# A change to a kernel

A Trainium2 kernel in Tile. Each change is traced through the code before it is run; then its result is given, and at the end why.

## The inputs

From the reference program:

~~~python
D_MODEL = 2048
BATCH = 1
SEQ = 512
DEPTH = 1
DEC_BATCH = 8
DEC_SEQ = 16
PAST_LEN = 256
CHUNK = 64
MIX_WIDTH = D_MODEL
CONV_WIDTH = MIX_WIDTH // 2
CONV_KERNEL = 31
CONV_STATE = CONV_KERNEL - 1
HG_WIDTH = MIX_WIDTH - CONV_WIDTH
HG_HEAD_DIM = 128
HG_HEADS = HG_WIDTH // HG_HEAD_DIM
HG_BLOCK = CHUNK // 4
D_FF = ((8 * D_MODEL + 767) // 768) * 256
IN_COLS = 2 * CONV_WIDTH + 4 * HG_WIDTH
SPLITS = [CONV_WIDTH, 2 * CONV_WIDTH, 2 * CONV_WIDTH + HG_WIDTH,
          2 * CONV_WIDTH + 2 * HG_WIDTH, 2 * CONV_WIDTH + 3 * HG_WIDTH]
ALPHA = (2.0 * DEPTH) ** 0.25
BETA = (8.0 * DEPTH) ** -0.25
LN_EPS = 1e-5
kernel_name = "hymba_conformer_hgrn2_stream_step"
_first_inputs = setup_inputs
_narrow_inputs = setup_inputs
~~~

The reference program's inputs, by name, type and shape:

~~~text
x_prompt: float32 [1, 512, 2048]
x_sample: float32 [8, 16, 2048]
cache_conv: float32 [1, 8, 30, 1024]
state_hgrn: float32 [1, 8, 8, 128, 128]
w_in: float32 [1, 2048, 6144]
b_in: float32 [1, 6144]
w_dw: float32 [1, 31, 1024]
b_dw: float32 [1, 1024]
conv_norm_g: float32 [1, 1024]
conv_norm_b: float32 [1, 1024]
hg_lower_bounds: float32 [2, 1024]
hg_norm_g: float32 [1, 128]
w_out: float32 [1, 2048, 2048]
ln1_g: float32 [1, 2048]
ln1_b: float32 [1, 2048]
w_gate: float32 [1, 2048, 5632]
w_up: float32 [1, 2048, 5632]
w_down: float32 [1, 5632, 2048]
ln2_g: float32 [1, 2048]
ln2_b: float32 [1, 2048]
~~~

## The kernel

This version passes the check below. Parts that the changes do not touch are left out, as marked.

~~~python
from collections import deque
from contextlib import ExitStack
import numpy as np
import concourse.bass as bass
import concourse.tile as tile
from concourse import mybir
from concourse._compat import with_exitstack
F32 = mybir.dt.float32
F32R = mybir.dt.float32r
U8 = mybir.dt.uint8
AF = mybir.ActivationFunctionType
ALU = mybir.AluOpType
AX = mybir.AxisListType
PSUM = bass.MemoryType.PSUM
P = 128
D = 2048
KD = D // P
NTOK = 640
TH = NTOK // 2
SEQ = 512
NB = 8
LB = 16
CW = 1024
CT = CW // P
TAPS = 31
HIST = TAPS - 1
HEADS = 8
DFF = 5632
FT = DFF // P
QUADS = FT // 2
PAIRS_OUT = KD // 2
DOWN = (1, 2, 6, 7, 4, 5, 3)
EARLY = 20
ALPHA = 2.0 ** 0.25
EPS = 1e-5
DEFER = 4
NORM_AT = 6
PRODUCTS = ((1, 2), (6, 7), (5, 3), (4,))
STORED = ((4,), (6, 7), (5, 3))
BUDGET = 2.5
PER_TRANSFER = 84
SHARE = 0.8
SPARE = 1.8
MIXERS = "c0 c1 h0 c2 h1 c3 c4 h2 c5 h3 c6 c7 h4 h5 h6 h7".split()
LEVELS = (2, 4, 8, 16, 32, 64)
C_BIN = 0
C_WDW = C_BIN + 48
C_BDW = C_WDW + CT * TAPS
C_CNG = C_BDW + CT
C_CNB = C_CNG + CT
C_LB = C_CNB + CT
C_NG = C_LB + 2 * HEADS
# ... lines 53 to 56 left out
NPAR = C_L2B + KD
M_ID = 0
M_ONES = M_ID + P
M_PAIRS = M_ONES + P
M_STREAM = M_PAIRS + P
NCON = M_STREAM + NB
@with_exitstack
def kernel_body(ctx, tc, xT, cacheT, s_in, w_in, w_out, w_last, w_gate, w_up, w_down,
                               params, consts, masks, yT, conv_p, hg_p, conv_s, hg_s):
    nc = tc.nc
    vec, act, pool, pe = nc.vector, nc.scalar, nc.gpsimd, nc.tensor
    cp = ctx.enter_context(tc.tile_pool(name="cp", bufs=1))
    wp = ctx.enter_context(tc.tile_pool(name="wp", bufs=3))
    xp = ctx.enter_context(tc.tile_pool(name="xp", bufs=1))
    tp = ctx.enter_context(tc.tile_pool(name="tp", bufs=4))
    sp = ctx.enter_context(tc.tile_pool(name="sp", bufs=2))
    dp = ctx.enter_context(tc.tile_pool(name="dp", bufs=1, space=bass.MemoryType.DRAM))
    pg = ctx.enter_context(tc.tile_pool(name="pg", bufs=2, space=PSUM))
    ph = ctx.enter_context(tc.tile_pool(name="ph", bufs=2, space=PSUM))
    def psg():
        return pg.tile([P, 2, 512], F32, tag="g", name="psg")
    def psd():
        return ph.tile([P, 2, 512], F32, tag="h", name="psd")
    def psh():
        return ph.tile([P, 1024], F32, tag="h", name="psh")
    def tmp(shape=(P, NTOK)):
        return tp.tile(list(shape), F32, tag="tmp", name="tmp")
    ctx.enter_context(tc.manual_schedule(engines={mybir.EngineType.PE, mybir.EngineType.DVE, mybir.EngineType.Activation}))
    mixer = ExitStack()
    hp = mixer.enter_context(tc.tile_pool(name="hp", bufs=1))
    par = cp.tile([P, NPAR], F32, name="par")
    con = cp.tile([P, NCON], F32, name="con")
    msk = cp.tile([P, len(LEVELS), P // 2], U8, name="msk")
    def col(i):
        return par[:, i:i + 1]
# ... lines 92 to 95 left out
    eps = cp.tile([P, 1], F32, name="eps")
    vec.memset(eps, EPS)
    warm = cp.tile([P, 1], F32, name="warm")
    def load_constants():
        nc.sync.dma_start(par, params)
        nc.sync.dma_start(con, consts)
        mraw = hp.tile([P, len(LEVELS), P // 2], F32, tag="s0", name="mraw")
        nc.sync.dma_start(mraw, masks)
        pool.tensor_copy(msk, mraw)
    lanes = []
    fillers = deque()
# ... lines 107 to 124 left out
    def fill():
        try:
            return next(fillers[0])
        except StopIteration:
            fillers.popleft()
            return 0.0
    def finish(g):
        for _ in g:
            pass
    def part(src, hi, lo, lows=None):
        act.copy(hi, src)
        low = lambda: vec.tensor_tensor(lo, src, hi.bitcast(F32), op=ALU.subtract)
        lows.append(low) if lows is not None else low()
    def columns(w, n=4):
        hi, lo = w
        return [(hi[:, P * q:P * (q + 1)], lo[:, P * q:P * (q + 1)]) for q in range(n)]
# ... lines 141 to 145 left out
    def take(ahead=None):
        if ahead is None:
            ahead = len(rings) - 1
        while (feed or sources) and len(ready) <= ahead:
# ... lines 150 to 153 left out
            hi, lo = (rings[0].tile([P, 512], F32R, tag=tag, name=tag, bufs=3 if rings[0] is wp else 1)[:, :n]
# ... lines 155 to 163 left out
    def settle():
        while lows:
            lows.popleft()()
    def feed_weights(*srcs, offset=2500):
        raws = []
        def width(src):
            return src.shape[-1] * (src.shape[1] if len(src.shape) == 3 else 1)
        def raw():
            if not raws:
                with tc.high_priority(offset=offset):
                    t = wp.tile([P, 1024], F32, tag="raw", name="raw")
# ... lines 175 to 187 left out
    def split(kt, half, src, lows=None):
        t = xp.tile([P, 2, TH], F32R, tag=f"x{kt}_{half}", name="x")
        part(src, t[:, 0], t[:, 1], lows)
        return t[:, 0], t[:, 1]
    background = deque()
    since = [0]
    def mac(out, w, x, start, stop):
        since[0] += 3 * len(x)
        if since[0] >= PER_TRANSFER and background:
            since[0] = 0
            background.popleft()()
        for ps, (xh, xl) in zip(out, x):
            pe.matmul(ps, w[0], xh, start=start, stop=False)
            pe.matmul(ps, w[0], xl, start=False, stop=False)
        for ps, (xh, xl) in zip(out, x):
            pe.matmul(ps, w[1], xh, start=False, stop=stop)
    def gemm(xs, out, done, each=None):
        for u in range(4):
            ws = take()
            for q in range(4):
                kt = 4 * u + q
                mac(out, ws[q], xs[kt], kt == 0, kt == KD - 1)
            tick()
            settle()
            if u == 3:
                credit[0] -= done() or 0.0
            if each:
                each(u)
    xs = {}
    def load_x(kt):
        t = tmp()
        with tc.high_priority(offset=5000):
            nc.sync.dma_start(t, xT[:, kt])
        xs[kt] = [split(kt, h, t[:, TH * h:TH * (h + 1)]) for h in range(2)]
# ... lines 222 to 239 left out
    lbt = cp.tile([P, 5 * HEADS], F32, name="lbt")
    lm, e0, e1, lb, oml = (lbt[:, HEADS * i:HEADS * (i + 1)] for i in range(5))
    def lower_bounds():
        l0, l1 = par[:, C_LB:C_LB + HEADS], par[:, C_LB + HEADS:C_LB + 2 * HEADS]
        vec.tensor_tensor(lm, l0, l1, op=ALU.max)
        vec.tensor_tensor(e0, l0, lm, op=ALU.subtract)
        vec.tensor_tensor(e1, l1, lm, op=ALU.subtract)
        act.activation(e0, e0, AF.Exp)
        act.activation(e1, e1, AF.Exp)
        vec.tensor_tensor(e1, e0, e1, op=ALU.add)
        vec.reciprocal(e1, e1)
        vec.tensor_tensor(lb, e0, e1, op=ALU.mult)
        vec.tensor_scalar(oml, lb, -1.0, 1.0, op0=ALU.mult, op1=ALU.add)
    def log_rsqrt(dst, v):
        act.activation(dst, v, AF.Ln)
        yield 0.0
        act.activation(dst, dst, AF.Exp, scale=-0.5)
    def newton(dst, v, scr):
        vec.tensor_tensor(scr, dst, dst, op=ALU.mult)
        vec.scalar_tensor_tensor(scr, scr, -0.5, v, op0=ALU.mult, op1=ALU.mult)
        vec.scalar_tensor_tensor(dst, scr, 1.5, dst, op0=ALU.add, op1=ALU.mult)
    def both(ps):
        return ps[:, :, :TH]
    def by_half(t):
        return t.rearrange("p (h n) -> p h n", h=2)
    HALF = QUADS * P
    s_d = {i: [dp.tile([P, HALF], F32, name=f"s{i}_{p}") for p in range(PAIRS_OUT)] for i in (5, 7, 6, 3)}
    def quarter_of(p, r, c):
        return w_down[2 * p + r, :, HALF * c:HALF * (c + 1)]
    def weight_sums():
        for terms in (lambda p: [(5, quarter_of(p, 1, 0), quarter_of(p, 1, 1)),
                                 (7, quarter_of(p, 0, 0), quarter_of(p, 1, 0))],
                      lambda p: [(6, s_d[5][p], quarter_of(p, 0, 0))],
                      lambda p: [(3, s_d[6][p], quarter_of(p, 0, 1))]):
            for p in range(PAIRS_OUT):
                for i, *two in terms(p):
                    for j in range(2):
                        out, x, y = (t[:, HALF // 2 * j:HALF // 2 * (j + 1)] for t in (s_d[i][p], *two))
                        background.append(lambda out=out, x=x, y=y: (act.dma_start(out, x),
                                                                     pool.dma_start(out, y, accum_op=ALU.add)))
    mixed = {}
    def new_mixed(i):
        if i % 2 == 0:
            mixed[i // 2, "pair"] = xp.tile([P, 2, NTOK], F32, tag=f"mx{i // 2}", name="mx")
        mixed[i] = mixed[i // 2, "pair"][:, i % 2]
        return mixed[i]
    def conv_tile(c):
# ... lines 287 to 289 left out
        u = hp.tile([P, HIST + SEQ], F32, tag="u", name="u", bufs=2)
        us = hp.tile([P, NB, HIST + LB], F32, tag="us", name="us", bufs=2)
# ... lines 292 to 295 left out
        def streams(ap):
            return ap.rearrange("p (b l) -> p b l", b=NB)
        def gate():
            act.activation(by_half(cv), both(pb), AF.Sigmoid, bias=col(C_BIN + CT + c))
        def glu():
            for out, a, g in ((u[:, HIST:HIST + TH], pa[:, 0, :TH], cv[:, :TH]),
                              (u[:, HIST + TH:], pa[:, 1, :SEQ - TH], cv[:, TH:SEQ]),
                              (us[:, :, HIST:], streams(pa[:, 1, SEQ - TH:TH]), streams(cv[:, SEQ:]))):
                vec.scalar_tensor_tensor(out, a, col(C_BIN + c), g, op0=ALU.add, op1=ALU.mult)
            st = tmp((P, HIST * (NB + 1)))
            pool.tensor_copy(st[:, :HIST], u[:, SEQ:])
            pool.tensor_copy(streams(st[:, HIST:]), us[:, :, LB:])
            pool.dma_start(conv_p[c], st[:, :HIST])
            pool.dma_start(conv_s[c], st[:, HIST:])
            fillers.append(conv_taps(c, u, us))
            return 1.0
# ... lines 312 to 334 left out
    csum = sp.tile([P, NTOK], F32, tag="sums", name="csum")
    def conv_sum(c):
        if c == 1:
            vec.tensor_tensor(csum, mixed[0], mixed[1], op=ALU.add)
        elif c > 1:
            vec.tensor_tensor(csum, csum, mixed[c], op=ALU.add)
    def mean_of(t, out, n):
        for i in range(0, n, TH):
            j = i // TH
            pe.matmul(out[:, 512 * j:512 * j + TH], ones, t[:, i:i + TH], start=True, stop=True)
    def conv_norm():
# ... lines 346 to 348 left out
        mv, *spare = [sp.tile([P, NTOK], F32, tag=tag, name="cn") for tag in ("xr", "xr", "sums")]
# ... lines 350 to 378 left out
    def by_half_ps(ps):
        return ps.rearrange("p (h n) -> p h n", h=2)[:, :, :TH]
    qm = hp.tile([P, NB, P], F32, name="qm")
    pool.memset(qm, 0.0)
    def silu_from(ps, dst, bias):
        sg = tmp()
        act.activation(by_half(sg), both(ps), AF.Sigmoid, bias=bias)
        vec.scalar_tensor_tensor(by_half(dst), both(ps), bias, by_half(sg), op0=ALU.add, op1=ALU.mult)
    def wide(tag):
        return sp.tile([P, NTOK], F32, tag=tag, name=tag, bufs=1)
    def blk(t, c):
        return t[:, P * c:P * (c + 1)]
    def chunks(t, n):
        return t[:, :P * n].rearrange("p (c t) -> p c t", t=P)
    def transposed(src, dst=None):
        ps = psh()
        for c in range(5):
            pe.transpose(blk(ps, c), blk(src, c), ident)
        if dst is not None:
            act.copy(dst, ps[:, :NTOK])
        return ps
    def head(h, each=None):
        nt = 2 * CT + h
        f, k, q, late = wide("a0"), wide("a1"), wide("a2"), {}
        def out():
            ps = psg()
            return ps, [ps[:, 0, :TH], ps[:, 1, :TH]]
        def forget():
            sf = tmp()
            act.activation(by_half(sf), both(pf), AF.Sigmoid, bias=col(C_BIN + nt + HEADS))
            vec.tensor_scalar(f, sf, oml[:, h:h + 1], lb[:, h:h + 1], op0=ALU.mult, op1=ALU.add)
            vec.tensor_scalar(k, f, -1.0, 1.0, op0=ALU.mult, op1=ALU.add)
            return 0.8
        def query():
            silu_from(pq, q, col(C_BIN + nt))
            lanes.append(recurrence(h, f, k, q, late))
            return 0.8
        def value():
            late["v"] = wide("a4")
            act.activation(by_half(late["v"]), both(pi), AF.Identity, bias=col(C_BIN + nt + 2 * HEADS))
        def output_gate():
            late["g"] = wide("a7")
            silu_from(pgt, late["g"], col(C_BIN + nt + 3 * HEADS))
            return 0.8
# ... lines 423 to 430 left out
    def recurrence(h, f, k, q, late):
        s0 = hp.tile([P, NB, P], F32, tag="s0", name="s0")
        pool.dma_start(s0, s_in[:, h].rearrange("b k v -> k b v"))
        a = wide("a3")
        def upper(t, c, m):
            return blk(t, c).rearrange("p (b two m) -> p b two m", two=2, m=m)[:, :, 1]
        ps = psh()
        for c in range(5):
            even = blk(q, c).rearrange("p (b two) -> p b two", two=2)[:, :, 0]
            pe.matmul(blk(ps, c)[:, :P // 2], blk(k, c), even, start=True, stop=True)
        fv, kv, qv = (t.rearrange("p (b two) -> p b two", two=2) for t in (f, k, q))
        vec.tensor_tensor(kv[:, :, 0:1], kv[:, :, 0:1], fv[:, :, 1:2], op=ALU.mult)
        yield -0.5
        for c in range(5):
            odd = blk(q, c).rearrange("p (b two) -> p b two", two=2)[:, :, 1]
            pe.matmul(blk(ps, c)[:, P // 2:], blk(k, c), odd, start=True, stop=True)
        by_pair = a.rearrange("p (c b two) -> p c two b", two=2, b=P // 2)
        for two in range(2):
# ... lines 449 to 451 left out
        tt = hp.tile([P, NTOK], F32, tag="tt", name="tt")
# ... lines 453 to 457 left out
        yield 0.9
        vt, kt = wide("a6"), wide("a5")
        for i, m in enumerate(LEVELS):
            if m == 16:
                transposed(late["v"], vt)
            nblk = 5 if m < LB else 4
            n = P * nblk
            ps = psh()
            for c in range(nblk):
                pe.matmul(ps[:, P // 2 * c:P // 2 * (c + 1)], blk(k, c), upper(q, c, m), start=True, stop=True)
            by_block = {"m": m, "b": P // (2 * m)}
            vec.copy_predicated(
# ... lines 470 to 477 left out
            vec.tensor_tensor(qv, qv, tv[:, :, 0:1].to_broadcast([P, nb, m]), op=ALU.mult)
            t2 = tt[:, off:off + nb]
            off += nb
            vec.tensor_tensor(t2.unsqueeze(2), tv[:, :, 0:1], tv[:, :, 1:2], op=ALU.mult)
            if m == 8:
                t16 = t2
                pool.tensor_copy(stream_blocks(qm), q[:, SEQ:].rearrange("p (b l) -> p b l", b=NB))
            t = t2
            yield 0.3
        t128 = t
        vms = []
        for g in range(2):
            vm = tmp((P, 4, P))
            vec.tensor_tensor(vm, blk(vt, 4).unsqueeze(1).to_broadcast([P, 4, P]),
                               smask[:, 4 * g:4 * g + 4].unsqueeze(2).to_broadcast([P, 4, P]), op=ALU.mult)
# ... lines 493 to 496 left out
        for c in range(4):
            pe.matmul(blk(pk, c), blk(kt, c), blk(vt, c), start=True, stop=True)
        st = hp.tile([P, 4, P], F32, tag="st", name="st")
        vec.tensor_copy(st[:, 0], blk(pk, 0))
        for c in range(1, 4):
            vec.scalar_tensor_tensor(st[:, c], st[:, c - 1], t128[:, c:c + 1], blk(pk, c),
                                     op0=ALU.mult, op1=ALU.add)
        pool.dma_start(hg_p[h], st[:, 3])
        for g in range(2):
            pe.matmul(pks[:, 512 * g:512 * (g + 1)], blk(kt, 4), vms[g], start=True, stop=True)
        yield -1.4
        po = psh()
        for c in range(5):
            pe.matmul(blk(po, c), blk(a, c), blk(vt, c), start=True, stop=c == 0)
            if 0 < c < 4:
                pe.matmul(blk(po, c), blk(q, c), st[:, c - 1], start=False, stop=True)
        for b in range(NB):
            pe.matmul(blk(po, 4), qm[:, b], s0[:, b], start=False, stop=b == NB - 1)
        for b in range(NB):
            vec.scalar_tensor_tensor(s0[:, b], s0[:, b], t16[:, 32 + b:33 + b], blk(pks, b),
                                     op0=ALU.mult, op1=ALU.add)
        pool.dma_start(hg_s[:, h].rearrange("b k v -> k b v"), s0)
        sq = tmp()
        act.activation(sq, po[:, :NTOK], AF.Square)
        yield -1.5
        sm = hp.tile([P, 3, 5], F32, tag="sm", name="sm", bufs=2)
# ... lines 523 to 528 left out
        newton(rs, ms, sc)
        on = tmp()
        vec.tensor_tensor(chunks(on, 5), chunks(po, 5), rs.unsqueeze(2).to_broadcast([P, 5, P]), op=ALU.mult)
        yield 1.2
# ... lines 533 to 536 left out
    def stream_blocks(t):
        base = t[:, 0, :LB]
        return bass.AP(base.tensor, base.offset, [list(base.ap[0]), [P + LB, NB], [1, LB]])
    ms = {kt: [None, None] for kt in range(KD)}
    def split_mixed(kt, h):
        ms[kt][h] = split(kt, h, mixed[kt][:, TH * h:TH * (h + 1)])
    def split_early(u):
        for kt in range(4 * u, min(4 * u + 4, KD - 1)):
            split_mixed(kt, 0)
        if u == 0:
            raw = wp.tile([P, 1024], F32, tag="raw", name="raw")
            nc.sync.dma_start(raw[:, :DEFER * P], w_last)
            last_w.extend(hp.tile([P, HIST + SEQ], F32R, tag="u", name="wl", bufs=2) for _ in range(2))
            part(raw[:, :DEFER * P], *(t[:, :DEFER * P] for t in last_w))
    last_w = []
    def split_second():
        for kt in range(KD - 1):
            split_mixed(kt, 1)
            yield 0.8
    for u in range(4):
        feed_weights(*(w_in[n][:, u // 2, 512 * (u % 2):512 * (u % 2 + 1)] for n in (0, CT)), offset=5000)
    for job in MIXERS[1:]:
        i = int(job[1])
        tiles = (CT + i, i) if job[0] == "c" else [2 * CT + HEADS * g + i for g in (1, 0, 2, 3)]
        for n in tiles:
            for u in range(2):
                feed_weights(w_in[n][:, u])
    for h in range(2):
        for n in range(KD):
            for u in range(2):
                feed_weights(w_out[n][:, u, :1024 - P * (u == 1 and h == 0 and n < DEFER)])
    products = [((w_gate, w_up)[i % 2][i // 2], i < EARLY) for i in range(2 * QUADS)]
    for wq, _ in products[:EARLY]:
        for s in range(2):
# ... lines 571 to 573 left out
    for job in MIXERS[1:]:
        i = int(job[1])
        if job[0] == "h":
            if i == NORM_AT:
                while fillers:
                    fill()
                lanes.append(conv_norm())
            head(i, split_early if i == HEADS - 1 else None)
            continue
        while taps_done[0] < i - 1:
            fill()
        conv_tile(i)
    fillers.append(split_second())
    res = {}
    hs = {kt: [None, None] for kt in range(KD)}
    def half(t, h):
        return t[:, TH * h:TH * (h + 1)]
    def res_pair(p, h):
        return res[p][:, :, TH * h:TH * (h + 1)]
    def pair_tmp():
        return tmp((P, 2, TH))
    def accumulate(sums, t, first):
        if first:
            vec.tensor_copy(sums, t)
        else:
            vec.tensor_tensor(sums, sums, t, op=ALU.add)
    def project(h, sums):
# ... lines 601 to 603 left out
        for p in range(KD // 2):
            ps = psg()
            xr = sp.tile([P, 2, TH], F32, tag="xr", name="xr")
            pool.dma_start(xr, xT[:, 2 * p:2 * p + 2, TH * h:TH * (h + 1)])
            wait = h == 0 and 2 * p < DEFER
            for j in range(2):
                kt = 0
                while kt < KD - wait:
                    for w in take():
                        mac([ps[:, j, :TH]], w, [ms[kt][h]], kt == 0, kt == KD - 1)
                        kt += 1
                    if kt in (8, KD - wait):
                        tick(SPARE)
                    settle()
            pend.append((p, ps, xr))
            if wait and 2 * p + 2 < DEFER:
                continue
            if wait:
                while lanes:
                    tick(SPARE)
                split_mixed(KD - 1, 0)
                split_mixed(KD - 1, 1)
                for p2, ps2, _ in pend:
                    for j in range(2):
                        mac([ps2[:, j, :TH]], wl[2 * p2 + j], [ms[KD - 1][h]], False, True)
                while fillers:
                    fill()
            for p2, ps2, xr2 in pend:
                if h == 0:
                    res[p2] = xp.tile([P, 2, NTOK], F32, tag=f"mx{p2}", name="res")
# ... lines 634 to 637 left out
    def mean_pair(sums, out):
        for j in range(2):
            pe.matmul(out, ones, sums[:, j], start=j == 0, stop=j == 1)
    def across(t):
        return t.unsqueeze(1).to_broadcast([P, 2, TH])
    h_d = [dp.tile([P, 2, NTOK], F32, name=f"h_d{p}") for p in range(KD // 2)]
    PAIRS = [0, 4, 1, 5, 2, 6, 3, 7]
    def norm1(h, sums):
# ... lines 646 to 651 left out
        for i in range(0, KD // 2 + 2 * step, step):
            for j in range(i, i + step):
                if j < KD // 2:
                    vec.tensor_tensor(pairs[j], pairs[j], across(mean[:, :TH]), op=ALU.subtract)
                if j >= 2 * step:
                    accumulate(sums, squares.popleft(), j == 2 * step)
            for j in range(i - step, i):
                if 0 <= j < KD // 2:
                    squares.append(pair_tmp())
                    act.activation(squares[-1], pairs[j], AF.Square)
            yield 1.4 * step
        var = psh()
        mean_pair(sums, var[:, :TH])
        t = pair_tmp()
        rs, (v, sc) = sums[:, 0], (t[:, 0], t[:, 1])
        act.activation(v, var[:, :TH], AF.Identity, bias=eps)
        yield from log_rsqrt(rs, v)
        yield 0.0
        newton(rs, v, sc)
        yield 1.2
        lows = deque()
        def run(n=4):
            n = min(n, len(lows))
            for _ in range(n):
                lows.popleft()()
            return 0.45 * n
        def affine(p):
            r = res_pair(p, h)
            for j in range(2):
                n = 2 * p + j
                act.activation(r[:, j], r[:, j], AF.Identity, bias=col(C_L1B + n), scale=col(C_L1G + n))
                if h == 0 or n >= KD // 2:
                    hs[n][h] = split(n, h, r[:, j], lows)
            if h == 1:
                pool.dma_start(h_d[p], res[p])
        if h == 0:
            for i, p in enumerate(PAIRS):
# ... lines 689 to 694 left out
            affine(p)
        else:
            for i in range(0, KD // 2, 2):
                for p in PAIRS[i:i + 2]:
# ... lines 699 to 712 left out
                yield run(3)
        while lows:
            yield run()
    def pair_sums():
        return sp.tile([P, 2, TH], F32, tag="sums", name="sums")
# ... lines 718 to 722 left out
    gp = ctx.enter_context(tc.tile_pool(name="gp", bufs=5))
    rings.append(gp)
    KH = KD // 2
    b11, b21 = [hs[k][0] for k in range(KH)], [hs[KH + k][0] for k in range(KH)]
    t1, t2, t3, t4 = [], [], [], []
    def combine(k):
        lower, upper = res[k // 2][:, k % 2], res[k // 2 + KH // 2][:, k % 2]
        h11, h12, h21, h22 = half(lower, 0), half(lower, 1), half(upper, 0), half(upper, 1)
        ta, tb = pair_tmp(), pair_tmp()
        vec.tensor_tensor(ta[:, 0], h12, h11, op=ALU.subtract)
        vec.tensor_tensor(ta[:, 1], h22, ta[:, 0], op=ALU.subtract)
        vec.tensor_tensor(tb[:, 0], h22, h12, op=ALU.subtract)
        vec.tensor_tensor(tb[:, 1], ta[:, 1], h21, op=ALU.subtract)
        return ta, tb
    def combined(k, ta, tb, lows):
        m = xp.tile([P, 2, 2, TH], F32R, tag=f"mx{k // 2 + KH // 2 * (k % 2)}", name="t12")
        part(ta, m[:, 0], m[:, 1], lows)
        t1.append((m[:, 0, 0], m[:, 1, 0]))
        t2.append((m[:, 0, 1], m[:, 1, 1]))
        m = sp.tile([P, 2, TH], F32R, tag=f"a{k}", name="t3", bufs=1)
        part(tb[:, 0], m[:, 0], m[:, 1], lows)
        t3.append((m[:, 0], m[:, 1]))
        t4.append(split(k, 1, tb[:, 1], lows))
    later = deque()
    def follow(budget=SHARE):
        spent = 0.0
        while later and spent < budget:
            cost, f = later.popleft()
            f()
            spent += cost
        return spent
    between = deque()
    def product(out, x, s):
        while between and (cost := next(between[0], None)) != SHARE:
            if cost is None:
                between.popleft()
        for q, c in enumerate(take()):
            k = 4 * s + q
            mac([out], c, [x[k]], k == 0, k == KH - 1)
        settle()
        follow()
    def early(store):
# ... lines 765 to 771 left out
        def first():
            act.copy(t[:, 0], ps[:, 0, :TH])
        def second():
            vec.tensor_tensor(t[:, 1], t[:, 0], ps[:, 1, :TH], op=ALU.add)
            pool.dma_start(store, t)
        later.extend([(SHARE, first), (0.4, second)])
        tick()
    def feed_quad(wq, stored):
        for s in range(2):
            a, mixes = {}, {}
            def mix(x, y, op):
                t = gp.tile([P, 512], F32, tag="S", name="S")
                vec.tensor_tensor(t, x, y, op=op)
                return t
            def raw(name, s=s, a=a):
                if not a:
                    with tc.high_priority(offset=2500):
                        for i in range(2):
                            t = wp.tile([P, 1024], F32, tag="raw", name="raw")
                            nc.sync.dma_start(t, wq[s, i])
                            a[f"1{i + 1}"], a[f"2{i + 1}"] = t[:, :512], t[:, 512:]
                return a[name]
            def s1(name, mixes=mixes, raw=raw):
                mixes[1] = mix(raw("21"), raw("22"), ALU.add)
                return raw(name)
            def s2(mixes=mixes, raw=raw):
                mixes[2] = mix(mixes[1], raw("11"), ALU.subtract)
                return mixes[2]
            forms = {
                1: lambda raw=raw: raw("11"),
                2: lambda s1=s1: s1("12"),
                6: s2,
                7: lambda raw=raw: mix(raw("11"), raw("21"), ALU.subtract),
                5: lambda mixes=mixes: mixes[1],
                3: lambda raw=raw, mixes=mixes: mix(raw("12"), mixes[2], ALU.subtract),
                4: (lambda s1=s1: s1("22")) if stored else lambda raw=raw: raw("22"),
            }
            for i in sum(STORED if stored else PRODUCTS, ()):
                feed.append(forms[i])
    banks = [psg, psd]
    def quad(stored, c11, c12, c21, c22, upper, lower):
        groups = PRODUCTS if stored is None else STORED
        bank = {}
        for group in groups:
            banks.reverse()
            ps = banks[0]()
            bank.update((i, ps[:, n, :TH]) for n, i in enumerate(group))
        operand = {1: b11, 2: b21, 3: b22, 4: t4, 5: t1, 6: t2, 7: t3}
        u, u2 = pair_sums(), pair_sums()
        p1 = u[:, 0]
        def add(out, x, i, op=ALU.add):
            return 0.4, lambda: vec.tensor_tensor(out, x, bank[i], op=op)
        sums = {
            2: [(0.0, lambda: act.copy(p1, bank[1])), add(c11, p1, 2)],
            7: [add(u[:, 1], p1, 6), add(u2[:, 0], u[:, 1], 7)],
            3: [add(c22, u2[:, 0], 5), add(u2[:, 1], u[:, 1], 5), add(c12, u2[:, 1], 3), (0.7, upper)],
        }
        sums.setdefault(4 if stored is None else 7, []).append(add(c21, u2[:, 0], 4, ALU.subtract))
        if stored is not None:
            pool.dma_start(p1, stored[:, 0])
            pool.dma_start(c11, stored[:, 1])
        for s in range(2):
            for i in sum(groups, ()):
                product(bank[i], operand[i], s)
                if s == 1:
                    later.extend(sums.get(i, []))
                    for f in after:
                        f()
        later.append((0.7, lower))
    act_d = [dp.tile([P, 2, NTOK], F32, name=f"act_d{j}") for j in range(QUADS)]
    t1_d = [dp.tile([P, 2, TH], F32, name=f"t1_d{jj}") for jj in range(QUADS // 2)]
    t2_d = [dp.tile([P, 2, TH], F32, name=f"t2_d{jj}") for jj in range(QUADS // 2)]
    def swiglu(j):
        stored = early_d[2 * j:2 * j + 2] if 2 * j < EARLY else [None, None]
        g = [sp.tile([P, NTOK], F32, tag="xr", name="gu") for _ in range(2)]
        def silu(e):
            sg = tmp()
            act.activation(sg, g[e], AF.Sigmoid)
            later.append((0.7, lambda: vec.tensor_tensor(g[e], g[e], sg, op=ALU.mult)))
        quad(stored[0], half(g[0], 0), half(g[0], 1), half(g[1], 0), half(g[1], 1),
             lambda: silu(0), lambda: silu(1))
        v = [tmp() for _ in range(2)]
        def store(e):
            vec.tensor_tensor(g[e], g[e], v[e], op=ALU.mult)
            pool.dma_start(act_d[j][:, e], g[e])
        if j == QUADS - 1:
            after.append(begin)
        if j >= QUADS // 2:
            steps = first_sums(j - QUADS // 2)
            between.append(steps)
        quad(stored[1], half(v[0], 0), half(v[0], 1), half(v[1], 0), half(v[1], 1),
             lambda: store(0), lambda: store(1))
    spaces = ([("x", k) for k in (*range(4), *range(8, 12))] + [("a", k) for k in range(4)] +
                   [("y", k) for k in (*range(8, 12), *range(4))] + [("x", k) for k in (*range(4, 8), *range(12, 16))] +
                   [("y", k) for k in (*range(12, 16), *range(4, 8))])
    ops = {i: [] for i in DOWN}
    progress = [-1, 0]
    def space(n):
        kind, k = spaces[n % len(spaces)]
        if kind == "a":
            return sp.tile([P, 2, TH], F32R, tag=f"a{k}", name="b", bufs=1)
        return xp.tile([P, 2, TH], F32R, tag=f"x{k}_{int(kind == 'y')}", name="b")
    def loads(i, jj):
        parts = {1: ("11",), 2: ("21",), "t1": ("12", "11"), 6: ("22", "t1"), 7: ("22", "12"), 4: ("t2", "21"),
                 5: ("t1",), 3: ("22",)}[i]
        if i == 1:
            tags = ["pre", "pre", "a4", "a5", "a6", "a7", "pre", "pre", "tmp", "tmp", "pre"][jj:jj + 1]
        elif i == "t1":
            tags = ["pre", "pre"]
        elif i == 3:
            tags = ["pre", "a4", "pre", "a5"][jj % 4:jj % 4 + 1]
        elif len(parts) == 1:
            tags = [("tmp", "pre")[jj % 4 < 2]]
        else:
            tags = [("pre", "pre"), ("tmp", "tmp"), ("tmp", "tmp")][jj % 3]
        out = []
        for tag, name in zip(tags, parts):
            if tag == "pre":
                t = gp.tile([P, 2, TH], F32, tag="pre", name="pre", bufs=2)
            elif tag == "xr":
                t = sp.tile([P, 2, TH], F32, tag="xr", name="pre2")
            elif tag[0] == "a":
                t = sp.tile([P, 2, TH], F32, tag=tag, name="pre1", bufs=1)
            else:
                t = pair_tmp()
            if name in ("t1", "t2"):
                src = (t1_d, t2_d)[name == "t2"][jj]
            else:
                src = half3(act_d[jj + QUADS // 2 * (int(name[0]) - 1)], int(name[1]) - 1)
            with tc.high_priority(offset=2500 if i == 1 else 0):
                pool.dma_start(t, src)
            out.append(t)
        return out
    def half3(t, h):
        return t[:, :, TH * h:TH * (h + 1)]
    def prepare(i):
        nth = DOWN.index(i)
        ahead = 4
        got, coming = deque(), deque(range(QUADS // 2))
        spare = len(spaces) // 2 - QUADS // 2
        for jj in range(QUADS // 2):
            while len(got) < ahead and coming:
                got.append(loads(i, coming.popleft()))
            if jj == 0:
                yield None
            t, *others = got.popleft()
            for o in others:
                vec.tensor_tensor(t, t, o, op=ALU.subtract)
                yield 0.85
            while nth and (progress[0] < nth - 1 or progress[0] == nth - 1 and
                           progress[1] < min(jj - spare + 2, QUADS // 2)):
                yield None
            hi, lo = (space(QUADS * nth + 2 * jj + n) for n in range(2))
            act.copy(hi, t)
            if i == 6:
                act.dma_start(t2_d[jj], t)
            yield None
            vec.tensor_tensor(lo, t, hi.bitcast(F32), op=ALU.subtract)
            ops[i].extend((hi[:, e], lo[:, e]) for e in range(2))
            yield 0.85
    def first_sums(jj):
        got = loads("t1", jj)
        yield 0.0
        for _ in range(6):
            yield SHARE
        vec.tensor_tensor(got[0], got[0], got[1], op=ALU.subtract)
        yield 0.85
        pool.dma_start(t1_d[jj], got[0])
    def begin():
        if not fillers:
            fillers.append(prepare(DOWN[0]))
        fill()
    def down_weights(i, p, j, n):
        w = {1: lambda: quarter_of(p, 0, 0), 2: lambda: quarter_of(p, 0, 1), 4: lambda: quarter_of(p, 1, 1)}
        return (w[i]() if i in w else s_d[i][p])[:, P * j:P * (j + n)]
    def runs(i):
        if i == DOWN[0]:
            return [(range(PAIRS_OUT), [(j, min(4, QUADS - j)) for j in range(0, QUADS, 4)])]
        return [((p,), [(j, min(8, QUADS - j)) for j in range(0, QUADS, 8)]) for p in range(PAIRS_OUT)]
    def feed_down(i):
        for group, turns in runs(i):
            for j, n in turns:
                step = 2 if n == 4 else 1
                for p in group[::step]:
                    feed_weights(*(down_weights(i, p + e, j, n) for e in range(step)))
    acts = []
    early_d = []
    after = []
    for wq, stored in products:
        feed_quad(wq, stored)
    for i in DOWN:
        feed_down(i)
    for i in range(EARLY):
        early_d.append(dp.tile([P, 2, TH], F32, name=f"early{i}"))
        early(early_d[i])
    while lanes:
        tick()
    b22 = [hs[KH + k][1] for k in range(KH)]
    for j in range(QUADS):
        swiglu(j)
    after.clear()
    def quarter(p, r, h):
        return res[p][:, r, TH * h:TH * (h + 1)]
    def down(i, done, between=None):
        nth = DOWN.index(i)
        progress[:] = [nth, 0]
        if 0 < nth < len(DOWN) - 1:
            fillers.append(prepare(DOWN[nth + 1]))
        fillers.extend(norms)
        norms.clear()
        bank = {}
        for group, turns in runs(i):
            for j0, n in turns:
                for p in group:
                    if j0 == 0 and len(group) == 1:
                        bank[p] = one_bank()
                    elif j0 == 0 and p % 2 == 0:
                        if p == 4:
                            follow(1e9)
                        pair = bank_pair()
                        bank.update({p: pair[:, 0], p + 1: pair[:, 1]})
                    if nth == 0 and p == 0 and j0 == 8:
                        fillers.append(prepare(DOWN[1]))
                    if nth == 0 and j0 == 4 * (1 + p // 2):
                        res[p] = xp.tile([P, 2, NTOK], F32, tag=f"mx{p}", name="res")
                        act.dma_start(res[p], h_d[p])
                    j = j0
                    while j < j0 + n:
                        while len(ops[i]) < min(j + 4, QUADS):
                            fill()
                        for w in take():
                            mac([bank[p]], w, [ops[i][j]], j == 0, j == QUADS - 1)
                            j += 1
                        if p == PAIRS_OUT - 1:
                            progress[1] = j // 2
                        tick(1.0 - follow())
                        settle()
                        if between is not None and p == PAIRS_OUT - 1:
                            between.popleft()() if between else None
                    if j == QUADS:
                        for q in ([p] if len(group) == 1 else [p - 1, p] if p % 2 else []):
                            later.extend(done(q, bank[q]))
    def bank_pair():
        banks.reverse()
        return banks[0]()[:, :, :TH]
    def one_bank():
        return bank_pair()[:, 0]
    def add(out, x, i=ALU.add, cost=0.5):
        return cost, lambda: vec.tensor_tensor(out, out, x, op=i)
    def twice(x):
        return x.unsqueeze(1).to_broadcast([P, 2, TH])
    def lower(p):
        return res[p][:, 1].rearrange("p (h t) -> p h t", h=2)
    def done1(p, x):
        two = res[p].rearrange("p r (h t) -> p r h t", h=2)
        return [(0.85, lambda r=r, op=op: vec.scalar_tensor_tensor(two[:, r], two[:, r], ALPHA, twice(x),
                                                                   op0=ALU.mult, op1=op))
                for r, op in ((0, ALU.add), (1, ALU.subtract))]
    def done2(p, x):
        return [add(quarter(p, 0, 0), x)]
    def done6(p, x):
        return [add(lower(p), twice(x), cost=0.85), add(quarter(p, 0, 1), x, ALU.subtract)]
    def done7(p, x):
        return [add(lower(p), twice(x), ALU.subtract, cost=0.85)]
    sums0 = []
    def done4(p, x):
        if p == 0:
            sums0.append(sp.tile([P, 2, TH], F32, tag="xr", name="sums0"))
        return [add(quarter(p, 1, 0), x, ALU.subtract),
                (0.85, lambda: accumulate(sums0[0], res_pair(p, 0), p == 0))]
    first = []
    def done5(p, x):
        if p == 0:
            first.append(sp.tile([P, 2, TH], F32, tag="xr", name="first"))
        return [add(quarter(p, 1, 1), x), add(quarter(p, 0, 1), x, ALU.subtract),
                (0.5, lambda: accumulate(first[0][:, 0], quarter(p, 1, 1), p == 0))]
    def pivot():
        mean = one_bank()
        pe.matmul(mean, ones, first[0][:, 0], start=True, stop=True)
        m = first[0][:, 1]
        act.activation(m, mean, AF.Copy, scale=2.0)
        yield 0.0
        for p in range(PAIRS_OUT):
            r = res_pair(p, 1)
            vec.tensor_tensor(r, r, across(m), op=ALU.subtract)
            yield 0.85
    def norm2_first(sums):
# ... lines 1059 to 1063 left out
        for p in range(PAIRS_OUT + 2):
            if p < PAIRS_OUT:
                r = res_pair(p, 0)
                vec.tensor_tensor(r, r, across(mean), op=ALU.subtract)
            yield 0.85
            if p > 1:
                accumulate(sums, squares.popleft(), p == 2)
            if 0 < p <= PAIRS_OUT:
                squares.append(pair_tmp())
                act.activation(squares[-1], res_pair(p - 1, 0), AF.Square)
            yield 0.85
            yield None
        var = one_bank()
        mean_pair(sums, var)
        t = pair_tmp()
        rs, (v, sc) = sums[:, 0], (t[:, 0], t[:, 1])
        act.activation(v, var, AF.Identity, bias=eps)
        yield from (None for _ in log_rsqrt(rs, v))
        yield None
        newton(rs, v, sc)
# ... lines 1084 to 1091 left out
    def norm2(h, stat, sums, squares):
# ... lines 1093 to 1096 left out
        vec.tensor_tensor(v, sc, stat[1], op=ALU.add)
        vec.tensor_scalar(v, v, 0.0, EPS, op0=ALU.max, op1=ALU.add)
        yield from log_rsqrt(rs, v)
        mine = (0, 2, 3, 5, 6, 7)
        if h == 0:
            yield 0.0
        else:
            for p in (1, 4):
                centred(p, h, pool, m)
            for p in mine[:3]:
                centred(p, h, vec, m)
# ... lines 1108 to 1117 left out
        for p in (1, 4):
            normed(p, h, pool, rs)
        for i, p in enumerate(mine):
            if i + 3 < len(mine):
                centred(mine[i + 3], h, vec, m)
            normed(p, h, vec, rs)
            scaled(p, h, vec if p in (5, 7) else None)
            if p in (2, 5):
                scaled(p - 1, h)
    def centred(p, h, eng, m):
        r = res_pair(p, h)
        eng.tensor_tensor(r, r, across(m), op=ALU.subtract)
    def normed(p, h, eng, rs):
        r = res_pair(p, h)
        eng.tensor_tensor(r, r, across(rs), op=ALU.mult)
    def scaled(p, h, second=None):
        r = res_pair(p, h)
        for j in range(2):
            n = 2 * p + j
            g, b = col(C_L2G + n), col(C_L2B + n)
            if j and second is not None:
                second.tensor_scalar(r[:, j], r[:, j], g, b, op0=ALU.mult, op1=ALU.add)
            else:
                act.activation(r[:, j], r[:, j], AF.Identity, bias=b, scale=g)
        nc.sync.dma_start(yT[2 * p:2 * p + 2, :, TH * h:TH * (h + 1)].rearrange("n p t -> p n t"), r)
    norms = []
    for i, done in zip(DOWN, (done1, done2, done6, done7, done4, done5)):
        down(i, done)
        if i == 4:
# ... lines 1147 to 1152 left out
    def total(j, terms, start, stop):
        for i, t in enumerate(terms):
            pe.matmul(stat[0][j], ones, t, start=start and i == 0, stop=stop and i == len(terms) - 1)
    def square(out, x):
        return 0.0, lambda: act.activation(out, x, AF.Square)
    def done3(p, x):
        r = quarter(p, 0, 1)
        if p == PAIRS_OUT - 1:
            last.append((r, x))
            return []
        pair, sq = res_pair(p, 1), pair_tmp()
        return [add(r, x), square(sq, pair), (0.85, lambda: accumulate(sums, pair, p == 0)),
                (0.85, lambda: accumulate(squares, sq, p == 0))]
    last = []
    def most():
        r, sq = quarter(PAIRS_OUT - 1, 1, 1), tmp((P, TH))
        act.activation(warm, eps, AF.Ln)
        act.activation(sq, r, AF.Square)
        def sum_up():
            pair = bank_pair()
            stat.append([pair[:, 0], pair[:, 1]])
            for j, t, partial in ((0, r, sums), (1, sq, squares)):
                total(j, [partial[:, 0], partial[:, 1], t], True, False)
        return sum_up
    rest = []
    down(DOWN[-1], done3, deque([lambda: None, lambda: None, lambda: rest.append(most()),
                                 lambda: None, lambda: rest.pop()()]))
    assert not fillers and not lanes
    (r, x), sq = last[0], tmp((P, TH))
    vec.tensor_tensor(r, r, x, op=ALU.add)
    act.activation(sq, r, AF.Square)
    total(0, [r], False, True)
    total(1, [sq], False, True)
    lanes.append(norm2(1, stat[0], sums, squares))
    while lanes:
        tick()
def _layout(inp):
    f = lambda a: np.ascontiguousarray(a)
    x = np.concatenate([inp["x_prompt"].reshape(SEQ, D), inp["x_sample"].reshape(NB * LB, D)], axis=0)
    def tiles(w):
        n = w.shape[1] // P
        return f(w.reshape(2, 8, P, n, P).transpose(3, 2, 0, 1, 4).reshape(n, P, 2, 1024))
    def quads(w):
        return f(w.reshape(2, 2, 4, P, QUADS, 2, P).transpose(4, 1, 0, 3, 5, 2, 6).reshape(QUADS, 2, 2, P, 1024))
    def cols(v):
        return v.reshape(-1, P).T
# ... lines 1199 to 1211 left out
    con[i, M_STREAM + i // LB] = 1.0
    msk = np.zeros((P, len(LEVELS), P // 2), np.float32)
    for j, m in enumerate(LEVELS):
        t = i.reshape(-1, 2, m)[:, 1].reshape(1, -1)
# ... lines 1216 to 1230 left out
_OUTS = [("yT", (KD, P, NTOK)), ("conv_p", (CT, P, HIST)), ("hg_p", (HEADS, P, P)),
         ("conv_s", (CT, P, NB * HIST)), ("hg_s", (NB, HEADS, P, P))]
def kernel(**inputs):
    import concourse.bacc as bacc
    from concourse.bass_utils import run_bass_kernel_spmd
    arrays = _layout({k: np.asarray(v) for k, v in inputs.items()})
    nc = bacc.Bacc("TRN2", target_bir_lowering=False, num_devices=1)
    args = [nc.dram_tensor(n, a.shape, mybir.dt.from_np(a.dtype), kind="ExternalInput").ap()
            for n, a in arrays.items()]
    args += [nc.dram_tensor("o_" + n, s, F32, kind="ExternalOutput").ap() for n, s in _OUTS]
    with tile.TileContext(nc) as tc:
        kernel_body(tc, *args)
    r = run_bass_kernel_spmd(nc, [arrays], core_ids=[0])
# ... lines 1244 to 1252 left out
~~~

## The check

Each version is built for the chip and then run in the instruction-level simulator with its race detector on. The run must end, and the outputs must be finite and agree with the reference within bounds. A version can fail by a data race, a semaphore race, a deadlock, NaN or inf, wrong values, a read of memory that it has not written, or a refusal by the build. The simulator fills memory that was never written with NaN and refuses most reads of bytes that still belong to an earlier tile. Tile gives a tile its slot at its first write; tiles of one tag take their slots in the order in which the code first writes them, while other ready work may be reordered; a deadlock over slots is found when the kernel is built.

## Change 1, to the kernel above

~~~diff
--- before.py
+++ after.py
@@ -839,8 +839,7 @@
                         f()
         later.append((0.7, lower))
     act_d = [dp.tile([P, 2, NTOK], F32, name=f"act_d{j}") for j in range(QUADS)]
-    t1_d = [dp.tile([P, 2, TH], F32, name=f"t1_d{jj}") for jj in range(QUADS // 2)]
-    t2_d = [dp.tile([P, 2, TH], F32, name=f"t2_d{jj}") for jj in range(QUADS // 2)]
+    sum_d = {n: [dp.tile([P, 2, TH], F32, name=f"t{n}_d{jj}") for jj in range(QUADS // 2)] for n in (1, 2, 3, 4)}
     def swiglu(j):
         stored = early_d[2 * j:2 * j + 2] if 2 * j < EARLY else [None, None]
         g = [sp.tile([P, NTOK], F32, tag="xr", name="gu") for _ in range(2)]
@@ -856,9 +855,8 @@
             pool.dma_start(act_d[j][:, e], g[e])
         if j == QUADS - 1:
             after.append(begin)
-        if j >= QUADS // 2:
-            steps = first_sums(j - QUADS // 2)
-            between.append(steps)
+        if j > QUADS // 2:
+            between.append(operand_sums(j - QUADS // 2 - 1, "pre", SHARE))
         quad(stored[1], half(v[0], 0), half(v[0], 1), half(v[1], 0), half(v[1], 1),
              lambda: store(0), lambda: store(1))
     spaces = ([("x", k) for k in (*range(4), *range(8, 12))] + [("a", k) for k in range(4)] +
@@ -871,37 +869,24 @@
         if kind == "a":
             return sp.tile([P, 2, TH], F32R, tag=f"a{k}", name="b", bufs=1)
         return xp.tile([P, 2, TH], F32R, tag=f"x{k}_{int(kind == 'y')}", name="b")
-    def loads(i, jj):
-        parts = {1: ("11",), 2: ("21",), "t1": ("12", "11"), 6: ("22", "t1"), 7: ("22", "12"), 4: ("t2", "21"),
-                 5: ("t1",), 3: ("22",)}[i]
-        if i == 1:
-            tags = ["pre", "pre", "a4", "a5", "a6", "a7", "pre", "pre", "tmp", "tmp", "pre"][jj:jj + 1]
-        elif i == "t1":
-            tags = ["pre", "pre"]
-        elif i == 3:
-            tags = ["pre", "a4", "pre", "a5"][jj % 4:jj % 4 + 1]
-        elif len(parts) == 1:
-            tags = [("tmp", "pre")[jj % 4 < 2]]
-        else:
-            tags = [("pre", "pre"), ("tmp", "tmp"), ("tmp", "tmp")][jj % 3]
-        out = []
-        for tag, name in zip(tags, parts):
-            if tag == "pre":
-                t = gp.tile([P, 2, TH], F32, tag="pre", name="pre", bufs=2)
-            elif tag == "xr":
-                t = sp.tile([P, 2, TH], F32, tag="xr", name="pre2")
-            elif tag[0] == "a":
-                t = sp.tile([P, 2, TH], F32, tag=tag, name="pre1", bufs=1)
-            else:
-                t = pair_tmp()
-            if name in ("t1", "t2"):
-                src = (t1_d, t2_d)[name == "t2"][jj]
-            else:
-                src = half3(act_d[jj + QUADS // 2 * (int(name[0]) - 1)], int(name[1]) - 1)
-            with tc.high_priority(offset=2500 if i == 1 else 0):
-                pool.dma_start(t, src)
-            out.append(t)
-        return out
+    def stored_act(r, c, jj):
+        return half3(act_d[jj + QUADS // 2 * (r - 1)], c - 1)
+    def staging(tag):
+        if tag == "pre":
+            return gp.tile([P, 2, TH], F32, tag="pre", name="pre", bufs=2)
+        if tag == "xr":
+            return sp.tile([P, 2, TH], F32, tag="xr", name="pre2")
+        if tag == "tmp":
+            return pair_tmp()
+        return sp.tile([P, 2, TH], F32, tag=tag, name="pre1", bufs=1)
+    def load(i, jj):
+        tags = {1: ("pre", "pre", "a4", "a5", "a6", "a7", "pre", "pre", "tmp", "tmp", "pre"),
+                3: ("pre", "a4", "pre", "a5")}.get(i, ("pre", "pre", "tmp", "tmp"))
+        t = staging(tags[jj % len(tags)])
+        plain = {1: (1, 1), 2: (2, 1), 3: (2, 2)}
+        with tc.high_priority(offset=2500 if i == 1 else 0):
+            pool.dma_start(t, stored_act(*plain[i], jj) if i in plain else sum_d[{6: 2, 7: 3, 4: 4, 5: 1}[i]][jj])
+        return t
     def half3(t, h):
         return t[:, :, TH * h:TH * (h + 1)]
     def prepare(i):
@@ -911,32 +896,47 @@
         spare = len(spaces) // 2 - QUADS // 2
         for jj in range(QUADS // 2):
             while len(got) < ahead and coming:
-                got.append(loads(i, coming.popleft()))
+                got.append(load(i, coming.popleft()))
             if jj == 0:
                 yield None
-            t, *others = got.popleft()
-            for o in others:
-                vec.tensor_tensor(t, t, o, op=ALU.subtract)
-                yield 0.85
+            t = got.popleft()
             while nth and (progress[0] < nth - 1 or progress[0] == nth - 1 and
                            progress[1] < min(jj - spare + 2, QUADS // 2)):
                 yield None
             hi, lo = (space(QUADS * nth + 2 * jj + n) for n in range(2))
             act.copy(hi, t)
-            if i == 6:
-                act.dma_start(t2_d[jj], t)
             yield None
             vec.tensor_tensor(lo, t, hi.bitcast(F32), op=ALU.subtract)
             ops[i].extend((hi[:, e], lo[:, e]) for e in range(2))
             yield 0.85
-    def first_sums(jj):
-        got = loads("t1", jj)
-        yield 0.0
-        for _ in range(6):
-            yield SHARE
-        vec.tensor_tensor(got[0], got[0], got[1], op=ALU.subtract)
-        yield 0.85
-        pool.dma_start(t1_d[jj], got[0])
+    def operand_sums(jj, tag, wait):
+        def pause(n):
+            for _ in range(n):
+                yield wait
+        def get(*at):
+            t = staging(tag)
+            pool.dma_start(t, stored_act(*at, jj))
+            return t
+        def put(n, out, x, y):
+            vec.tensor_tensor(out, x, y, op=ALU.subtract)
+            yield 0.85
+            pool.dma_start(sum_d[n][jj], out)
+        a, b = get(1, 2), get(1, 1)
+        yield from pause(4)
+        yield from put(1, a, a, b)
+        b = get(2, 2)
+        yield from pause(4)
+        yield from put(2, b, b, a)
+        a = get(2, 1)
+        yield from pause(4)
+        yield from put(4, a, b, a)
+        yield from pause(2)
+        b = get(2, 2)
+        yield from pause(2)
+        a = get(1, 2)
+        yield from pause(5)
+        yield from put(3, b, b, a)
+        yield from pause(2)
     def begin():
         if not fillers:
             fillers.append(prepare(DOWN[0]))
@@ -992,6 +992,7 @@
                         bank.update({p: pair[:, 0], p + 1: pair[:, 1]})
                     if nth == 0 and p == 0 and j0 == 8:
                         fillers.append(prepare(DOWN[1]))
+                        fillers.append(operand_sums(QUADS // 2 - 1, "xr", None))
                     if nth == 0 and j0 == 4 * (1 + p // 2):
                         res[p] = xp.tile([P, 2, NTOK], F32, tag=f"mx{p}", name="res")
                         act.dma_start(res[p], h_d[p])
~~~

### Trace

**Step 1. The hunks, in order.**
- `t1_d`, `t2_d` become `sum_d[n][jj]`, n in 1..4, jj in 0..10: 44 DRAM tiles `[P, 2, TH]` named `t{n}_d{jj}`.
- `swiglu`: `j >= QUADS // 2` becomes `j > QUADS // 2`. The appended generator becomes `operand_sums(j - 12, "pre", SHARE)`.
- `loads` becomes `stored_act`, `staging` and `load`: one tile per jj, tags `pre` (2 slots), `tmp`, `xr`, `a4`..`a7`.
- `prepare` loses its subtracts and the `t2_d` store.
- `first_sums` becomes `operand_sums`, which makes four sums per jj.
- `down` appends `operand_sums(10, "xr", None)` to `fillers` after `prepare(DOWN[1])`.

**Step 2. Constants.** FT = 5632 / 128 = 44, so QUADS = 22 and QUADS // 2 = 11. EARLY = 20, so `stored` is `None` for j >= 10, and each quad then runs all of `PRODUCTS`: 7 products times 2 values of s, 14 calls of `product`.

**Step 3. Algebra.** Are the four sums the former ones?
- `put(1, a, a, b)` gives A12 - A11, the old t1.
- `put(2, b, b, a)` gives A22 - t1, the old t2.
- `put(4, a, b, a)` gives t2 - A21, the old operand 4.
- `put(3, b, b, a)` gives A22 - A12, the old operand 7.

The map `{6: 2, 7: 3, 4: 4, 5: 1}` picks them correctly. All are fp32 SBUF tiles on the vector engine with full partitions and the same starting quadrant. The outputs that alias an input cover exactly the same elements. The values are right wherever the puts run.

**Step 4. Sources.** For which jj is `act_d[jj + 11]` written in time? The generator at j = 12 handles jj = 0 and reads `act_d[0]` and `act_d[11]`, both from earlier swiglus. At j = 21 it handles jj = 9 and reads `act_d[9]` and `act_d[20]`. The deferred `store(1)` of j = 20 sits in `later`, which `follow()` drains during the first quad of j = 21. jj = 10 needs `act_d[21]` and is left to `down`. Every jj from 0 to 10 has a generator, so the shifted condition drops none.

**Step 5. Slots of `pre` inside one generator.** A12 and A11 take both slots. After `put(1)` A11 is dead, so A22 takes its slot while t1 lives. After `put(2)` and the store of t1, A21 takes t1's slot. After `put(4)` the second A22 and A12 follow the same way. Slots come from a free pool, so at most two tiles are live.

**Step 6. `pre` shared with `prepare(1)` at j = 21.** `after` calls `begin` in the second quad once s is 1, so after products 8 to 14. After product 8 it loads L0 and L1 with tag `pre`, while t1 and A22 hold the slots. Can A21, first written at product 9, be stuck behind L1?
- `put(2)` at product 9 frees t1's slot for L0.
- The fills after products 9 and 10 run `act.copy(hi, t)` and the `lo` subtract of L0, which frees its slot for L1.
- The fills after products 11 and 12 do the same for L1.
- A21 then gets a slot, and `put(4)` at the start of product 13 comes later in vector order than both `lo` subtracts.

No cycle forms over these tiles.

**Step 7. Pacing.** `product` resumes the generator until it yields `SHARE`:
`while between and (cost := next(between[0], None)) != SHARE:`.
The 0.85 yields of `put` are passed over, so each call consumes exactly one pause. The pauses are 4 + 4 + 4 + 2 + 2 + 5 + 2 = 23. The generator ends on call 24.
- First trip, j = 12: 14 calls in its second quad and 14 in the first quad of j = 13, 28 in all. 24 are enough.
- Middle trip, j = 16: the same 28.
- j = 20: second quad 14, first quad of j = 21 14. It completes before the next append.
- Last trip, j = 21, jj = 9: appended before the second quad, it gets 14 calls, and the swiglu loop then ends.

**Step 8. How far does jj = 9 get in 14 calls?** Calls 1 to 4 are the first pause. Call 5 runs `put(1)` and loads A22. Call 9 runs `put(2)` and loads A21. Call 13 runs `put(4)` and its store. Calls 13 and 14 use the `pause(2)`. The second `get(2, 2)` would come on call 15 and `put(3)` on call 22. Neither call happens in that quad.

**Step 9. Does anything else resume it?** After the loop stand `after.clear()` and the definitions. `down` has a parameter also called `between`, which hides the outer deque; it is `None`, or the short deque of lambdas in the last call. `down` calls `fill`, `tick`, `follow`, `settle` and `mac`, not `product`. `fill` draws on `fillers` only, and the jj = 9 generator is in `between`. The only printed `next(between[0], None)` is in `product`. `tick` is left out and is not guessed at. The old `first_sums` had 6 pauses and finished within the last 14 calls, so it left no remainder to drain.

**Step 10. The reader.** `prepare(7)` runs jj = 0..10, and `load(7, 9)` issues `pool.dma_start(t, sum_d[3][9])`. The only writer of that DRAM tile is the store in `put(3)` for jj = 9, which is never emitted. The tile has no first write, so its read has no source. Other entries: n = 1, 2, 4 at jj = 9 are written on calls 5, 9 and 13.

**Step 11. The filler for jj = 10.** It is queued after `prepare(2)` and before `prepare(6)`, which `down(2)` appends. `fill` takes fillers from the front, so all four stores likely precede `load(6, 10)` in the code. Its `None` yields match those of `prepare`. The `xr` slots were freed by the last `g` tiles, and `sums0` asks for one only in `down(4)`. This place holds.

**Step 12. Weighing.** One fault stands and it holds on every schedule: `sum_d[3][9]` is read by the operand load of product 7 without ever being written. If the read were let through, the NaN fill would spread through operand 7 into the output, but the unwritten read comes first. The forecast is a failure as a read of never-written memory, with NaN as the less likely label.

Verdict before the run: it reads memory that it has not written, or goes out of bounds (chance of passing: 5 in 100).

### Result

The version produced NaN or inf.

~~~text
NonfiniteError: t3_d9_10674 has 81920 nan elements, 100%
~~~

## Trying a fix

Steps 8 to 10 already found this fault: the generator for jj = 9 stops after 14 of its 24 calls, so its `put(3)` never stores. The message's `t3_d9` is `sum_d[3][9]`, and 81920 is 128 * 2 * 320, the whole tile, hence 100%.

~~~diff
--- before.py
+++ after.py
@@ -971,4 +971,6 @@
         swiglu(j)
     after.clear()
+    fillers.extend(between)
+    between.clear()
     def quarter(p, r, h):
         return res[p][:, r, TH * h:TH * (h + 1)]
~~~

The unfinished generator now follows `prepare(1)` in `fillers` and precedes `prepare(2)`, so its store is emitted long before `prepare(7)` reads the tile. It holds no live `pre` tile when it is moved, so two slots likely suffice. Its ten remaining yields are numbers, as other fillers give. The risk is the left-out `tick` and delayed fillers; demand calls of `fill` should still finish them in order. Chance of passing: 87 in 100.

The patched version passed the check.

The run confirms that draining the leftover generator through `fillers` is enough; the patched version was not run on a chip. The patch cures the fault: the missing store is now emitted before `prepare(7)`. The tail of jj = 9 now runs from `fillers`, outside the calls of `product`, and `prepare(2)` waits behind it. Calling `finish` on that generator after the swiglu loop is another place, untested.

## Why change 1 failed

The deciding rule is that every read of a float DRAM tile that the kernel allocates needs an emitted write before it; it rests on the code and the stated NaN fill. Before the change, `first_sums` had six pauses and ended on call 7 of 14, so even a generator appended before the last `quad` emitted its store.

A chip would be harmed too (not run): by the code, operand 7 would take whatever that DRAM held.

The trace in hindsight. Failure through the unwritten `sum_d[3][9]` was forecast with the right cause. Steps 8 to 10 decided it; recounted, they hold.

Step 12 and the verdict misjudged only the label, in "NaN as the less likely label": the simulator reported a NonfiniteError. The message names `t3_d9` itself and not an output, which fits "the unwritten read comes first".

Step 9 left `tick`, an omitted function, open; the wholly NaN tile settles that nothing emitted the missing store ahead of the read. The pass of the patched version fits this, since its one hunk only gives the leftover generator a driver. That the failing version reached the simulator also bears out step 6: the build found no deadlock over slots.

To carry over. When work is spread over a paced generator, count its pauses against the resumes left after its last append; a generator still suspended when its only driver ends emits no further stores, and each buffer that it had still to fill and that is read later needs another driver or another writer.
